# A change to a kernel

A Trainium2 kernel in Tile. Each change is traced through the code before it is run; then its result is given, and at the end why.

## The inputs

From the reference program:

~~~python
D_MODEL = 1024
BATCH = 1
SEQ = 512
DEPTH = 1
DEC_BATCH = 8
DEC_SEQ = 8
PAST_LEN = 4096
PAGE_SIZE = 128
SSM_INNER = D_MODEL
SSM_HEAD_DIM = 64
SSM_HEADS = SSM_INNER // SSM_HEAD_DIM
SSM_GROUPS = 2
SSM_STATE = 128
SSM_CONV = 4
SSM_CHUNK = 64
SSM_CONV_DIM = SSM_INNER + 2 * SSM_GROUPS * SSM_STATE
ML_HEADS = 4
ML_V_DIM = D_MODEL // ML_HEADS
ML_QK_DIM = ML_V_DIM // 2
ML_INNER = ML_HEADS * ML_V_DIM
ML_QK_WIDTH = ML_HEADS * ML_QK_DIM
ML_CHUNK = 64
MIX_WIDTH = SSM_INNER + ML_INNER
IN_WIDTH = SSM_INNER + SSM_CONV_DIM + SSM_HEADS + 2 * ML_QK_WIDTH + ML_INNER + 2 * ML_HEADS + ML_INNER
N_MEM = 256
X_HEADS = 4
X_HEAD_DIM = D_MODEL // X_HEADS
X_WIDTH = X_HEADS * X_HEAD_DIM
FFN_HIDDEN = ((8 * D_MODEL + 3 * 256 - 1) // (3 * 256)) * 256
EPS = 1e-6
kernel_name = 'hymba_ssd_mlstm_memxattn_step'
~~~

## The kernel

This version passes the check below. Parts that the changes do not touch are left out, as marked.

~~~python
from contextlib import ExitStack
import ml_dtypes
import numpy as np
import concourse.bacc as bacc
import concourse.bass as bass
import concourse.tile as tile
from concourse import mybir
from concourse.bass_utils import run_bass_kernel_spmd
F32 = mybir.dt.float32
F32R = mybir.dt.float32r
BF16 = mybir.dt.bfloat16
AF = mybir.ActivationFunctionType
ALU = mybir.AluOpType
AX = mybir.AxisListType
PSUM = bass.MemoryType.PSUM
P = 128
T = 576
# ... lines 18 to 20 left out
KT = 8
# ... lines 22 to 94 left out
def build(nc, tc, ctx, I, O):
    V, A, G, S, TE = nc.vector, nc.scalar, nc.gpsimd, nc.sync, nc.tensor
    mm = TE.matmul
    cp = ctx.enter_context(tc.tile_pool(name="const", bufs=1))
    wp = ctx.enter_context(tc.tile_pool(name="weights", bufs=1))
    big = ctx.enter_context(tc.tile_pool(name="big", bufs=1))
# ... lines 101 to 106 left out
    def SL(slot, name, dt=F32, shape=(P, KT, T)):
        return big.tile(list(shape), dt, name=name, tag="s%d" % slot, bufs=1)
# ... lines 109 to 134 left out
            raw = wp.tile([P, 1024], F32, name="raw", tag="raw", bufs=2)
# ... lines 136 to 139 left out
        hi, lo = [(pool or wp).tile([P, 1024], F32R, name=k, tag=k, bufs=NWX if pool else 3) for k in ("whi", "wlo")]
# ... lines 141 to 148 left out
    def split(hi, lo, src, eng=None):
        A.copy(hi, src)
        (eng or V).tensor_tensor(lo, src, hi.bitcast(F32), op=ALU.subtract)
# ... lines 152 to 169 left out
    pows, ssq_mm, rops, rows = [], [], [], []
    def rstd_cols(ssq, chunks, name, d=1024.0, alloc=None):
# ... lines 172 to 186 left out
        V.tensor_tensor(a, y, y, op=ALU.mult)
        V.scalar_tensor_tensor(a, a, -0.5, v, op0=ALU.mult, op1=ALU.mult)
        rops.append(V.scalar_tensor_tensor(r, a, 1.5, y, op0=ALU.add, op1=ALU.mult))
# ... lines 190 to 202 left out
        s = pool.tile([P, w], F32, name=name, tag="ssq", bufs=2)
        return s
    def add_sq(pool, ssq, src, j, w=T, eng=None, t0=0, q=None):
# ... lines 206 to 209 left out
                q = pool.tile([P, T if w > 320 else 320], F32, name="sq", tag="sq", bufs=2)
# ... lines 211 to 218 left out
    ml = stv.enter_context(tc.tile_pool(name="ml", bufs=1, reuse_waits="tile"))
# ... lines 220 to 241 left out
    wi = [[wp.tile([P, 1024], F32R, name=k, tag=k, bufs=3) for k in ("whi", "wlo")] for _ in range(2)]
    raws = [wp.tile([P, 1024], F32, name="raw", tag="raw", bufs=2) for _ in range(2)]
# ... lines 244 to 269 left out
    st = ExitStack()
    sp = st.enter_context(tc.tile_pool(name="startp", bufs=1, reuse_waits="tile"))
    ssqx = sp.tile([P, 640], F32, name="ssqx")
    G.memset(ssqx[:, T:640], 1.0)
    with tc.high_priority(offset=300), tc.issue_after(uhk.ins), tc.issue_after(ulk.ins):
# ... lines 275 to 279 left out
    with tc.issue_after(stop.ins), tc.high_priority(offset=300):
# ... lines 281 to 287 left out
    with tc.issue_after(last[0].ins), tc.issue_after(last[1].ins):
        w3 = split_w(I["win"][4], cut=1024)
    ps0.append([BP("ps_in")[:, :256], None])
    stop = gemm(ps0[3][0], [(*w3, KT)], U, UL, 0, 256)
    with tc.issue_after(stop.ins), tc.high_priority(offset=300):
        rstd_rows(rx, CHUNKS, rxb)
    st.close()
    def in_tile(i, evac, cut=CUT):
        if i < 5:
            for (t0, n), ps in zip(HALVES, ps0[i - 1]):
                if ps is None:
# ... lines 299 to 302 left out
        else:
            with tc.issue_after(pows[0].ins), tc.issue_after(rops[0].ins):
                w = split_w(I["win"][i], cut=cut, acc=True)
# ... lines 306 to 310 left out
    bcp = stb.enter_context(tc.tile_pool(name="bcp", bufs=1, reuse_waits="tile"))
# ... lines 312 to 314 left out
    gp_ = stgp.enter_context(tc.tile_pool(name="gates", bufs=1, reuse_waits="tile"))
# ... lines 316 to 321 left out
    def gate_tile():
        with tc.issue_after(rops[0].ins):
            hi, lo = split_w(I["win"][0], cut=1024)
        h3, l3 = [w.rearrange("p (k c) -> p k c", c=P) for w in (hi, lo)]
        V.tensor_copy(h3[:, :, 64:104], l3[:, :, 0:40])
        for t0, n in HALVES:
            ps = GP("ps_in")[:, :n]
            for k in range(KT):
                mm(ps[0:104, :], h3[:, k, 0:104], U(k, t0, n), start=k == 0, stop=k == KT - 1, skip_group_check=True)
                mm(ps[0:40, :], h3[:, k, 0:40], UL(k, t0, n), start=False, stop=k == KT - 1, skip_group_check=True)
# ... lines 332 to 335 left out
            A.activation(xc, xc, AF.Identity, bias=gb[0:40, :], scale=C32("sgn")[0:40, :])
    st = ExitStack()
    cv = st.enter_context(tc.tile_pool(name="conv", bufs=1, reuse_waits="tile"))
    convo = cv.tile([P, 12, 27], F32, name="convo")
    cst = cv.tile([P, 12, NB, 3], F32, name="cst")
    S.dma_start(cst, I["convst"])
    def conv_tile(j, dst):
# ... lines 343 to 356 left out
        A.activation(ac[:, 0:600], cb[:, 0:600], AF.Identity, scale=PAR("convw", 4 * j), bias=PAR("convb", j))
# ... lines 358 to 363 left out
    qk = SL(1, "qk")
# ... lines 365 to 375 left out
    st.close()
# ... lines 377 to 379 left out
    S.dma_start(rmask, I["rmask"])
# ... lines 381 to 385 left out
    A.activation(e1, e1, AF.Exp, scale=-1.0)
    pl = row("pl", 36)
    V.tensor_scalar(pl, e1, L1P[9], None, op0=ALU.mult)
    for k in range(8, -1, -1):
        V.scalar_tensor_tensor(pl, pl, L1P[k], e1, op0=ALU.add, op1=ALU.mult)
    V.scalar_tensor_tensor(pl, x36, 0.0, pl, op0=ALU.max, op1=ALU.add)
# ... lines 392 to 394 left out
    V.tensor_tensor_scan(cum, rmask, la, 0.0, op0=ALU.mult, op1=ALU.add)
    r4 = slice(32, 36)
    r1 = row("r1", 100)
    with tc.issue_after(pows[0].ins):
        G.memset(r1, 0.0)
    A.copy(r1[0:16, :], cum[0:16, :])
    A.copy(r1[32:48, :], pl[0:16, :])
    i2, mrw, mp = row("i2"), row("mrw", tag="xg"), row("mp", tag="pl")
    l2, gpr = row("l2", tag="e1"), row("gpr", tag="rmask")
    G.tensor_copy(l2[r4, :], la[r4, :])
    G.memset(l2[r4, TP:T:8], NEG)
# ... lines 406 to 409 left out
    V.tensor_tensor_scan(mrw[r4, :], l2[r4, :], i2[r4, :], 0.0, op0=ALU.add, op1=ALU.max)
# ... lines 411 to 415 left out
    V.tensor_tensor(sx[r4, :], cum[r4, :], mrw[r4, :], op=ALU.subtract)
    V.tensor_tensor(sx[r4, :], sx[r4, :], mp[r4, :], op=ALU.add)
    V.tensor_tensor(gpr[r4, :], ig[r4, :], cum[r4, :], op=ALU.subtract)
    V.tensor_tensor(gpr[r4, :], gpr[r4, :], mp[r4, :], op=ALU.subtract)
    r2 = row("r2", 4, tag="i2")
    A.copy(r1[64:68, :], gpr[r4, :])
    A.copy(r1[96:100, :], sx[r4, :])
    A.copy(r2, mrw[r4, :])
    V.tensor_copy(cdup, cum[0:16, TP:T].unsqueeze(1).to_broadcast([16, 2, TS]))
    A.copy(mrow, r2[:, TP:T])
    btt, d1t = row("btt", 48, BF16, tag="ig"), row("d1t", 48, tag="e1")
    for st_, src, n in ((cumst, cum[0:16, :], 16), (sxst, sx[r4, :], 4)):
# ... lines 428 to 432 left out
        V.tensor_tensor(d1, src, bt, op=ALU.subtract)
        V.tensor_copy(bt, d1)
        A.copy(st_[32:32 + n, :], bt)
        V.tensor_tensor(d1, d1, bt, op=ALU.subtract)
        A.copy(st_[64:64 + n, :], d1)
    with tc.high_priority(offset=1000):
        psc = MP("ps_ct")
        for c in range(4):
            TE.transpose(psc[:, c * 104:c * 104 + 100], r1[:, c * P:(c + 1) * P], ident[0:100, 0:100])
            TE.transpose(psc[:, c * 104 + 100:c * 104 + 104], r2[:, c * P:(c + 1) * P], ident[0:4, 0:4])
        A.copy(CT[:, 0:4, :], psc[:, 0:416].rearrange("p (c k) -> p c k", c=4))
        psc = MP("ps_ct2")
        TE.transpose(psc[:TS, 0:100], r1[:, TP:T], ident[0:100, 0:100])
        TE.transpose(psc[:TS, 100:104], r2[:, TP:T], ident[0:4, 0:4])
# ... lines 447 to 450 left out
        V.tensor_tensor(wend[:, 0:4, :], en[:, :, 0:16], CT[:, 0:4, 0:16], op=ALU.subtract)
# ... lines 452 to 456 left out
        V.tensor_tensor(wend[:TS, 4, :], pse[:TS, 0:16], CT[:TS, 4, 0:16], op=ALU.subtract)
# ... lines 458 to 462 left out
        A.activation(expnm, CT[:, 0:4, 100:104], AF.Exp, scale=-1.0)
        V.tensor_scalar(ncum, CT[:, 0:4, 0:16], -1.0, None, op0=ALU.mult)
    S.dma_start(O["mo"][:, 0:1], r2[:, 511:512])
    S.dma_start(O["mo"][:, 1:9], r2[:, 519:576:8])
    stgp.close()
    y = xs
    st = ExitStack()
    sd = st.enter_context(tc.tile_pool(name="ssd", bufs=1, reuse_waits="tile"))
    maskp4 = C16("maskp").unsqueeze(1).to_broadcast([P, 4, P])
    def ssd_prompt(g):
# ... lines 473 to 485 left out
        for c in range(4):
# ... lines 487 to 492 left out
            xdt.append(xd)
# ... lines 494 to 504 left out
            hs.append(h)
        S.dma_start(O["ssmp"][:, g * 512:(g + 1) * 512], hs[4].rearrange("p h k -> p (h k)"))
        for j in range(4):
# ... lines 508 to 510 left out
            for k in range(2):
# ... lines 512 to 520 left out
                lms.append(lm)
# ... lines 522 to 540 left out
    def stacks(pool, a, b, hb, nb=1):
# ... lines 542 to 547 left out
        V.tensor_tensor(sa_[l, :], a[r, :], sa_[r, :].bitcast(F32), op=ALU.subtract)
        A.copy(sb_[r, :], b[r, :])
        V.tensor_tensor(sb_[o, :], b[r, :], sb_[r, :].bitcast(F32), op=ALU.subtract)
# ... lines 551 to 553 left out
    sd = st2.enter_context(tc.tile_pool(name="ssds", bufs=1, side="right", reuse_waits="tile"))
# ... lines 555 to 579 left out
    for g in range(2):
# ... lines 581 to 587 left out
        V.tensor_tensor(lm, pb3[:TS], CT[:TS, 4, 8 * g:8 * g + 8].unsqueeze(2).to_broadcast([TS, 8, TS]), op=ALU.subtract)
        G.tensor_tensor(lm, lm, masks8, op=ALU.add)
# ... lines 590 to 607 left out
    for b in range(4):
        hns = [sd.tile([P, 16, 64], F32, name="h0", tag="t4", bufs=3) for _ in range(2)]
        for hb in range(2):
            S.dma_start(hns[hb], I["h0"][4 * hb + b])
# ... lines 612 to 617 left out
        for hb in range(2):
            bb, hn, (bst, xst) = 4 * hb + b, hns[hb], hbs[hb]
            bm = sd.tile([96, 256], F32R, name="bm", tag="bm", bufs=1)
            A.activation(bm, bst.bitcast(F32), AF.Copy, scale=C32("bmask")[:96, b:b + 1])
# ... lines 622 to 637 left out
    st.close()
    stb.close()
    zp = stv.enter_context(tc.tile_pool(name="zp", bufs=1, reuse_waits="tile"))
    for j in range(1, 8):
        qk_tile(j)
    vt4 = SL(2, "vt4", F32, (P, 4, 4, 258))
# ... lines 644 to 669 left out
    def v_evac(h):
        def ev(c, ps):
            if c < 4:
                for i in range(2):
                    A.activation(vt4[:, c + i, h, 0:256], ps[:, 256 * i:256 * i + 256], AF.Copy, scale=rx[:, c + i:c + i + 1])
            else:
                A.copy(vts[:TS, h, 0:256], ps[TS:P, 0:256])
                V.tensor_tensor(vts[:TS, h, 0:256], vts[:TS, h, 0:256], ps[:TS, 0:256], op=ALU.add)
                A.activation(vts[:TS, h, 0:256], vts[:TS, h, 0:256], AF.Copy, scale=rx[:TS, 4:5])
        return ev
    for h in range(4):
        gemm_tok(I["wv"][h], U, UL, CHUNKS, v_evac(h), True)
    st = ExitStack()
    mp_ = st.enter_context(tc.tile_pool(name="mlp", bufs=1, reuse_waits="tile"))
# ... lines 684 to 691 left out
        V.tensor_tensor(d, d, ex, op=ALU.max)
# ... lines 693 to 696 left out
        V.tensor_tensor(v, d, d, op=ALU.mult)
        V.tensor_tensor(v, v, ss, op=ALU.mult)
        V.tensor_scalar(v, v, 1.0 / 256.0, EPS, op0=ALU.mult, op1=ALU.add)
        G.tensor_tensor(yy, v, C32("nhalf")[:, :n4], op=ALU.pow)
        V.tensor_tensor(a, yy, yy, op=ALU.mult)
        V.scalar_tensor_tensor(a, a, -0.5, v, op0=ALU.mult, op1=ALU.mult)
        V.scalar_tensor_tensor(a, a, 1.5, yy, op0=ALU.add, op1=ALU.mult)
        V.tensor_tensor(a, a, d, op=ALU.mult)
# ... lines 705 to 721 left out
        V.tensor_tensor(dm, dm, pss, op=ALU.mult)
# ... lines 723 to 754 left out
    ms = st2.enter_context(tc.tile_pool(name="mls", bufs=1, side="right", reuse_waits="tile"))
# ... lines 756 to 765 left out
    G.tensor_tensor(ds_, ds_, masks4, op=ALU.add)
# ... lines 767 to 782 left out
    for hb in range(2):
# ... lines 784 to 789 left out
        for b in range(4):
            bb = 4 * hb + b
            c0 = ms.tile([P, 4, 258], F32, name="c0", tag="t4", bufs=3)
            S.dma_start(c0, I["c0"][bb])
# ... lines 794 to 797 left out
            A.activation(km, kst.bitcast(F32), AF.Copy, scale=C32("bmask")[:96, b:b + 1])
# ... lines 799 to 813 left out
        A.activation(ex, psx[:, 0:1], AF.Exp, scale=-1.0)
# ... lines 815 to 822 left out
    st.close()
    def tmp():
        return ml.tile([P, 512], F32, name="tmp", tag="tmp", bufs=2)
    def z_evac(j):
        def ev(t0, n, ps):
            t = tmp()[:, 0:n]
            V.tensor_tensor(ps, ps, rxb[:, t0:t0 + n], op=ALU.mult)
            A.activation(t, ps, AF.Tanh, scale=0.5)
            V.scalar_tensor_tensor(t, t, 1.0, ps, op0=ALU.add, op1=ALU.mult)
            yj = y[:, j, t0:t0 + n]
            V.scalar_tensor_tensor(yj, t, 0.5, yj, op0=ALU.mult, op1=ALU.mult)
            add_sq(None, ssqg[j // 4], yj, j % 4, n, t0=t0, q=t)
        return ev
    ssqg = [zp.tile([P, 640], F32, name="ssqg%d" % g) for g in range(2)]
    for g in range(2):
        G.memset(ssqg[g][:, T:640], 1.0)
    for j in range(8):
        in_tile(21 + j, z_evac(j))
    big0 = ctx.enter_context(tc.tile_pool(name="big0", bufs=1, side="right", reuse_waits="tile"))
    def SL0(name, dt=F32R):
        return big0.tile([P, KT, T], dt, name=name, tag="s0", bufs=1)
# ... lines 844 to 849 stand in the diff
        gn_rc[g] = ssqg[g], rstd_cols([ssqg[g]], CHUNKS, "rg%d" % g, 512.0, GP)
    def gn_apply(g):
        rb, rc = gn_rc[g]
        rb = rb[:, 0:T]
# ... lines 854 to 867 stand in the diff
    mixm_l = SL(4, "mixm_l", F32R)
    ogs = ml.tile([P, KT, TS], F32, name="ogs")
    def og_evac(j):
        def ev(t0, n, ps):
            t = tmp()[:, 0:n]
            V.tensor_tensor(t, ps, rxb[:, t0:t0 + n], op=ALU.mult)
            A.activation(t, t, AF.Tanh, scale=0.5)
            hm = qk[:, 4 * (j % 2) + j // 2, t0:t0 + 256]
            V.scalar_tensor_tensor(hm, t[:, 0:256], 1.0, hm, op0=ALU.add, op1=ALU.mult)
            if t0:
                G.tensor_copy(ogs[:, j, :], t[:, 256:320])
        return ev
    GN = {0: lambda: gn_stats(0), 1: lambda: gn_stats(1), 2: lambda: gn_apply(0), 4: lambda: gn_apply(1)}
# ... lines 881 to 889 left out
    ph = ctx.enter_context(tc.tile_pool(name="rows", bufs=1, reuse_waits="tile"))
    spb.close()
    pn.append(ctx.enter_context(tc.tile_pool(name="pn", bufs=1, space=PSUM, reuse_waits="tile")))
    def ssq_tile(name):
        ssq = ph.tile([P, 640], F32, name=name, tag="ssq", bufs=2)
# ... lines 895 to 905 left out
    def pre_parts(i, x, h_, l_, gain, js=range(8)):
        t0, n = HALVES[i]
        c = slice(t0, t0 + n)
        for j in js:
            A.activation(h_[:, j, c], x[:, j, c], AF.Copy, scale=PAR(gain, j))
            V.scalar_tensor_tensor(l_[:, j, c], x[:, j, c], PAR(gain, j), h_[:, j, c].bitcast(F32),
                                   op0=ALU.mult, op1=ALU.subtract)
    def pre_sums(i, x, ssq, js=range(8)):
        t0, n = HALVES[i]
        for j in js:
            add_sq(ph, ssq, x[:, j, t0:t0 + n], j, n, t0=t0)
# ... lines 917 to 919 left out
        rstd_rows(rc, HCHUNKS[i], rb, B1)
        return rc
    def rb_tile(name):
        return ph.tile([P, T], F32, name=name, tag="rb", bufs=2)
    recent = {}
    def weights(key, src, n=1024, pool=None, cut=CUT, acc=False):
        for kept in recent.values():
            for k, w in kept:
                if k == key:
                    return w
        kept = recent.setdefault(pool, [])
        kept.append((key, split_w(src, n, cut, acc, pool)))
        if len(kept) > (NWX if pool else 3):
            kept.pop(0)
        return kept[-1][1]
    f = SL(5, "f_mix")
    st = ExitStack()
    at = st.enter_context(tc.tile_pool(name="attn", bufs=1, reuse_waits="tile"))
    PRE = [("xo", 0), ("xo", 1), ("g", 0), ("u", 0), ("g", 1), ("u", 1), ("g", 2), ("u", 2), ("g", 4), ("g", 5), ("u", 4),
           ("u", 5)]
    pre = dr.tile([P, len(PRE), 1024], F32, name="pre")
    evs, ahead = [], []
    def presplit(n):
        while ahead:
            n_, c, t_ = ahead.pop(0)
            h_ = at.tile([P, 1024], F32R, name="preh", tag="prh", bufs=1)
            with tc.issue_after(evs[-1].ins):
                A.copy(h_[:, c], t_[:, c])
            V.tensor_tensor(t_[:, c], t_[:, c], h_[:, c].bitcast(F32), op=ALU.subtract)
            G.dma_start(pre[:, n_, c], t_[:, c])
        for _ in range(n):
            n_ = turns.pop(0)
            k, j = PRE[n_]
            c = slice(512 if j == 5 else 0, 1024)
            t_ = at.tile([P, 1024], F32, name="prel", tag=("pr", "prl", "mv")[n_ % 3], bufs=1)
# ... lines 955 to 961 stand in the diff
        def __init__(s, j):
            s.j = j
            s.r1 = wp.tile([P, 1024], F32, name="raw", tag="raw", bufs=2)
# ... lines 965 to 985 stand in the diff
            fh, fl = ((s.h1, s.l1), (s.h2, s.l2), (s.h3, s.l3), (s.h4, s.l4))[w // 2]
            c0 = 4 * (w % 2)
            for k in range(4):
                c = slice((c0 + k) * P, (c0 + k + 1) * P)
                mm(ps, fh[:, c], b[0][:, k, :], start=start and k == 0, stop=False, skip_group_check=True)
                mm(ps, fh[:, c], b[1][:, k, :], start=False, stop=False, skip_group_check=True)
                m = mm(ps, fl[:, c], b[0][:, k, :], start=False, stop=k == 3, skip_group_check=True)
            return m
        def out(s, a, i):
            return f[:, s.j + a, EH[i]]
        def keep(s, a, i, ps):
# ... lines 997 to 1021 stand in the diff
            hm, g_ = qk[:, 4 * (j % 2) + j // 2, EH[i]], ghalf[:, j:j + 1]
# ... lines 1023 to 1054 stand in the diff
            V.scalar_tensor_tensor(memh[:, 1, k, :], memraw[:, k, :], PAR("g_mem", k), memh[:, 0, k, :].bitcast(F32),
                                   op0=ALU.mult, op1=ALU.subtract)
            add_sq(ph, ssqm, memraw[:, k, :], k, 256)
    rmem = {}
    def memory_norm():
        rmem[0] = rstd_cols([ssqm], CHUNKS[:2], "rmem", alloc=B1)
        rstd_rows(rmem[0], CHUNKS[:2], rmem_b, B1)
    def o2_evac(j):
        def ev(t0, n, ps):
            fj = f[:, j, t0:t0 + n]
            V.tensor_tensor(fj, fj, ps, op=ALU.add)
            add_sq(ph, ssq, fj, j, n, t0=t0)
            evs.append(A.activation(fj, fj, AF.Copy, scale=PAR("g_pmix", j)))
        return ev
    def out2(j, i):
        return gemm2([(*weights(("o", j), I["wout"][j, 1], cut=1024), KT)], act(mixm_h), act(mixm_l), o2_evac(j), "ps_o2", [i])
    rb, rb2 = rb_tile("po_rb"), rb_tile("p2_rb")
    ssq2 = ssq_tile("ssq2")
    def wm_split(i):
        split_w(I["wmk"][6 + i] if i < 2 else I["wmv"][3][:, i - 2, :], to=wm[i])
    def chain2(i, js):
# ... lines 1076 to 1086 stand in the diff
            S.dma_start(memraw[:, k:k + 2, :], I["memT"][:, k:k + 2, :])
    out2(0, 1)
    out2(1, 1)
    presplit(2)
    wmh, wml = SL0("wmh").rearrange("p k t -> p (k t)"), SL(2, "wml", F32R).rearrange("p k t -> p (k t)")
    wm = [(wmh[:, 1024 * i:1024 * i + 1024], wml[:, 1024 * i:1024 * i + 1024]) for i in range(4)]
    wm_split(0)
    wm_split(1)
    for j in range(2, 4):
        out2(j, 1)
        out2(j, 0)
        presplit(2 * (j < 3))
        memory(range(4 * j - 8, 4 * j - 4))
        wm_split(j)
    memory_norm()
    x = SL(1, "x1")
    S.dma_start(x[:, 0:4, :], I["xT"][:, 0:4, :])
    S.dma_start(x[:, 4:8, :], I["xT"][:, 4:8, :])
    for j in range(4, 8):
        out2(j, 1)
    m = out2(7, 0)
    with tc.issue_after(m.ins):
        rc = rstd_cols([ssq], HCHUNKS[1], "po1", alloc=B0)
    m = out2(6, 0)
    with tc.issue_after(m.ins):
        rstd_rows(rc, HCHUNKS[1], rb, B0)
    u2h = SL(3, "u2h", F32R)
    u2l = SL(4, "u2l", F32R)
    chain2(1, range(0, 4))
    out2(5, 0)
# ... lines 1117 to 1123 stand in the diff
    def mem_key(h, ws=None):
        mk = aq.tile([P, 2, 2, 256], F32R, name="mk", tag="mk", bufs=1)
        mo = aq.tile([P, 2, 256], F32, name="mko", tag="mo", bufs=2)
        for kk in range(2):
            ps = GP("ps_mk")[:, 0:256]
            m = gemm(ps, [(*(ws[kk] if ws else split_w(I["wmk"][2 * h + kk])), KT)], mem_act(0), mem_act(1), 0, 256)
            V.tensor_tensor(mo[:, kk, :], ps, rmem_b, op=ALU.mult)
            split(mk[:, 0, kk, :], mk[:, 1, kk, :], mo[:, kk, :], None if ws else G)
        S.dma_start(O["mk"][:, 2 * h:2 * h + 2, :], mo)
        return (mk, m) if ws else mk
    def mem_value(h, ws=None):
        mv = at.tile([P, 2, 2, 256], F32R, name="mv", tag="mv", bufs=1)
        mo = aq.tile([P, 2, 256], F32, name="mvo", tag="mo", bufs=2)
        def ev(_, ps):
            for c in range(2):
                A.activation(mo[:, c, :], ps[:, c * 256:(c + 1) * 256], AF.Copy, scale=rmem[0][:, c:c + 1])
            split(mv[:, 0], mv[:, 1], mo)
            S.dma_start(O["mv"][:, :, h * 256:(h + 1) * 256], mo)
        m = gemm_tok(I["wmv"][h], mem_act(0), mem_act(1), CHUNKS[:2], ev, units=ws)
        return (mv, m) if ws else mv
    qh = SL0("qh")
    ql = SL(2, "ql", F32R)
    qsm = aq.tile([P, 8, TS], F32, name="qsm")
    def xq(j, i):
        return gemm2([(*weights(("xq", j), I["wxq"][j], cut=1024 if i else CUT), KT)], act(u2h), act(u2l), q_evac(j), "ps_xq", [i])
    def q_evac(j):
        def ev(t0, n, ps):
            c = slice(t0, t0 + 256)
            A.copy(qh[:, j, c], ps[:, 0:256])
            V.tensor_tensor(ql[:, j, c], ps[:, 0:256], qh[:, j, c].bitcast(F32), op=ALU.subtract)
# ... lines 1154 to 1157 left out
    scol = aq.tile([P, 4], F32, name="scol")
    nscol = aq.tile([P, 4], F32, name="nscol")
# ... lines 1160 to 1162 left out
    def attn_scores(h, mk):
        pr = at.tile([P, 4, 256], F32, name="pr", tag="pr", bufs=1)
        mx = aq.tile([P, 4], F32, name="mx", tag="mx", bufs=2)
        sm = aq.tile([P, 4], F32, name="sm", tag="sm", bufs=2)
        for tp in range(2):
# ... lines 1168 to 1179 left out
            for t2 in range(2):
                t = 2 * tp + t2
                A.activation(pr[:, t, :], pss[:, t2 * 256:(t2 + 1) * 256], AF.Exp, scale=scol[:, t:t + 1],
# ... lines 1183 to 1188 left out
    def attn_values(h, pr, mv):
        prh = at.tile([P, 2, 512], F32R, name="prh", tag="prh", bufs=1)
        prl = at.tile([P, 2, 512], F32R, name="prl", tag="prl", bufs=1)
        for m in range(2):
# ... lines 1193 to 1195 left out
            split(prh[:, m, :], prl[:, m, :], pst)
        for dv in range(2):
# ... lines 1198 to 1204 left out
            split(oh[:, j, 0:TP], ol[:, j, 0:TP], pso)
    kv = [s5[:, 1024 * i:1024 * i + 1024] for i in range(3)]
    turn = [0]
    def cached(src):
        t_ = kv[turn[0] % len(kv)].rearrange("p (h m) -> p h m", h=4)
        turn[0] += 1
        S.dma_start(t_, src)
        return t_
    def pick(dst, hb, src, lhs, name):
        for pair in range(2):
            ps = (B0, B1)[pair](name)
            for b2 in range(2):
                b = 2 * pair + b2
                o = ps[:, 256 * b2:256 * b2 + 256]
                for d in range(2):
                    t_ = cached(src[4 * hb + b, :, d])
                    for h in range(4):
                        mm(o[32 * h:32 * h + 32, :], lhs(h, d), t_[:, h, :], start=d == 0, stop=d == 1,
# ... lines 1223 to 1230 left out
    def attn_samples_k(hb):
        pr, pt = s5[:, 3072 + 256 * hb:3328 + 256 * hb], s5[:, 3584 + 256 * hb:3840 + 256 * hb]
        pick(pr, hb, I["kc"], lambda h, d: qsm[:, 2 * h + d, 32 * hb:32 * hb + 32], "ps_sa")
        mx = aq.tile([P, 1], F32, name="mxs")
        sm = aq.tile([P, 1], F32, name="sms")
        V.reduce_max(mx, pr, axis=AX.X)
        V.tensor_scalar(mx, mx, -1.0 / 16.0, None, op0=ALU.mult)
        A.activation(pr, pr, AF.Exp, scale=1.0 / 16.0, bias=mx, accum_out=sm)
        V.reciprocal(sm, sm)
        V.tensor_scalar(pr, pr, sm, None, op0=ALU.mult)
# ... lines 1241 to 1244 left out
    def attn_samples_v(hb):
        pt, ot = s5[:, 3584 + 256 * hb:3840 + 256 * hb], s5[:, 4096 + 256 * hb:4352 + 256 * hb]
        tt = slice(TP + 32 * hb, TP + 32 * hb + 32)
        pick(ot, hb, I["vc"], lambda h, m: pt[:, m * P + 32 * h:m * P + 32 * h + 32], "ps_os")
# ... lines 1249 to 1255 left out
        V.tensor_tensor(ol4, p4, oh4.bitcast(F32), op=ALU.subtract)
# ... lines 1257 to 1259 left out
    mv, m = mem_value(3, wm[2:])
# ... lines 1261 to 1292 left out
        pr = attn_scores(h, mk)
# ... lines 1294 to 1301 left out
    st.close()
    bx = ctx.enter_context(tc.tile_pool(name="bx", bufs=1, reuse_waits="tile"))
    wxs = ExitStack()
    wx = wxs.enter_context(tc.tile_pool(name="wx", bufs=1, reuse_waits="tile"))
    f = SL(4, "f_xo")
    ssq = ssq_tile("ssqxo")
    def xo(j, i, pool=None):
        t0, n = EHALVES[i]
        ps, w = GP("ps_xo")[:, :n], weights(("xo", j), I["wxo"][j], pool=pool, cut=1024)
        def step(k0, k1):
# ... lines 1312 to 1314 left out
            add_sq(ph, ssq, ps, j if i == 0 else XO1.index(j), n, t0=t0)
            return m, A.activation(f[:, j, t0:t0 + n], ps, AF.Copy, scale=PAR("g_postx", j))
        return step
    u3h = SL(3, "u3h", F32R)
    u3l = SL(5, "u3l", F32R)
# ... lines 1320 to 1328 left out
    def at_(p, fn, *a):
        plan.append((p, len(plan), lambda: fn(*a)))
    W, B = {}, {}
    def load(key, src):
        W[key] = wp.tile([P, 1024], F32, name="raw", tag="raw", bufs=2)
        S.dma_start(W[key], src)
    def cast(key, low, pool=None):
        hi, lo = [(pool or wp).tile([P, 1024], F32R, name=k, tag=k, bufs=NWX if pool else 3) for k in ("whi", "wlo")]
# ... lines 1337 to 1341 left out
    def low3(u):
        hi, lo = w3[:, 2 * u, :], w3[:, 2 * u + 1, :]
        V.tensor_tensor(lo, W["gu"[u], 3], hi.bitcast(F32), op=ALU.subtract)
        W["gu"[u], 3] = hi, lo
    def product(key, bank, i, k, xh, xl, order=None):
        t0, n = EHALVES[i]
        if k == 0:
            B[key, i] = bank[0]("ps_" + bank[1])[:, :n]
# ... lines 1350 to 1362 left out
        V.tensor_tensor(a, y, y, op=ALU.mult)
        V.scalar_tensor_tensor(a, a, -0.5, v, op0=ALU.mult, op1=ALU.mult)
        V.scalar_tensor_tensor(r, a, 1.5, y, op0=ALU.add, op1=ALU.mult)
# ... lines 1366 to 1382 left out
        V.tensor_tensor(c, c, o, op=ALU.add)
# ... lines 1384 to 1393 left out
    def low(i, j):
        V.tensor_tensor(u3l[:, j, E[i]], f[:, j, E[i]], u3h[:, j, E[i]].bitcast(F32), op=ALU.subtract)
# ... lines 1396 to 1405 left out
    def xo_evac(n_, j):
        ps = B[("xo", j), 1]
        q = ph.tile([P, 320], F32, name="sq", tag="sq", bufs=2)[:, :288]
        A.activation(q if n_ else ssq[:, E[1]], ps, AF.Square)
        A.activation(f[:, j, E[1]], ps, AF.Copy, scale=PAR("g_postx", j))
# ... lines 1411 to 1415 left out
    for n_, j in enumerate(XO1):
# ... lines 1417 to 1432 left out
    H = []
# ... lines 1434 to 1437 left out
    def hidden(j, i):
        if not H:
            H.extend((SL0("hh0"), SL(2, "hl0", F32R)))
        split(H[0][:, j, E[i]], H[1][:, j, E[i]], ct[:, (j + i) % 2, :])
# ... lines 1442 to 1460 left out
    for n_, (key, p) in enumerate(order):
        src = I[{"xo": "wxo", "g": "wgate", "u": "wup"}[key[0]]][key[1]]
# ... lines 1463 to 1469 left out
    def minus(out, a, b):
        V.tensor_tensor(out, a, b, op=ALU.subtract)
    blocks = {}
    def parts(n_):
        k = 5 if n_ < 3 else 1
        if k not in blocks:
            blocks[k] = bx.tile([P, 16, 288], F32R, name="b5", tag="b5") if k == 5 else SL(1, "b1", F32R, (P, 16, 288))
        return [blocks[k][:, 4 * m:4 * m + 4, :] for m in ((2, 3), (0, 1), (0, 1), (2, 3))[n_ - 1]]
    def high(n_, src):
        A.copy(parts(n_)[0], src)
    def lows(n_, src):
        hi, lo = parts(n_)
        V.tensor_tensor(lo, src, hi.bitcast(F32), op=ALU.subtract)
    b11, b21, b22 = [[t_[:, 4 * k:4 * k + 4, c] for t_ in (u3h, u3l)] for k, c in ((0, E[0]), (1, E[0]), (1, E[1]))]
    for p, out, a, b in ((17.1, B11, B12, B11), (17.5, B12, B22, B12), (17.95, B22, B22, B11), (18.4, B21, B21, B22)):
        at_(p, minus, out, a, b)
    for n_, p, q, src in ((3, 17.95, 18.8, B12), (4, 18.85, 19.25, B21), (1, 21.05, 21.45, B11), (2, 21.5, 22.3, B22)):
# ... lines 1487 to 1491 left out
    def K3(t_):
        return t_.rearrange("p (k c) -> p k c", c=P)
    class Pair:
        def __init__(s, j, up, hh, hl):
            s.j, s.up, s.hh, s.hl = j, up, hh, hl
            s.src = I["wup" if up else "wgate"]
            s.r1 = wp.tile([P, 1024], F32, name="raw", tag="raw", bufs=2)
            S.dma_start(s.r1, s.src[j])
        def load(s):
            s.r2 = fp.tile([P, 1024], F32, name="rawx", tag="rawx", bufs=2)
            S.dma_start(s.r2, s.src[s.j + 1])
            s.l1 = fp.tile([P, 1024], F32R, name="wacc", tag="wacc", bufs=2)
            s.low(s.l1, s.r1, s.j)
        def low(s, out, raw, j, c=slice(0, 1024)):
            if ("gu"[s.up], j) in PRE:
                G.dma_start(out, pre[:, PRE.index(("gu"[s.up], j)), c])
            else:
                A.activation(out, raw, AF.Copy, scale=-1.0)
                G.dma_start(out, s.src[j, :, c], accum_op=ALU.add)
        def high1(s):
            s.h1 = wp.tile([P, 1024], F32R, name="whi", tag="whi", bufs=3)
            A.copy(s.h1, s.r1)
        def sums(s):
            V.tensor_tensor(sw[:, LB], s.r2[:, LA], s.r2[:, LB], op=ALU.add)
            V.tensor_tensor(sw[:, LA], sw[:, LB], s.r1[:, LA], op=ALU.subtract)
        def parts2(s):
            s.h2, s.l2 = [wp.tile([P, 1024], F32R, name=k, tag=k, bufs=3) for k in ("whi", "wlo")]
            split(s.h2, s.l2, sw)
        def diffs(s):
            V.tensor_tensor(s.r2[:, LA], s.r1[:, LA], s.r2[:, LA], op=ALU.subtract)
            V.tensor_tensor(s.r1[:, LB], s.r1[:, LB], sw[:, LA], op=ALU.subtract)
        def place3(s):
            s.h3, s.l3 = [wp.tile([P, 1024], F32R, name=k, tag=k, bufs=3) for k in ("whi", "wlo")]
            s.low(s.l3[:, LA], s.r2[:, LB], s.j + 1, LB)
        def parts3(s):
            s.h4, s.ls = [t_[:, 0:4, 288 + P * s.up:416 + P * s.up] for t_ in (u3h, u3l)]
            A.copy(s.h3, s.r2)
            V.tensor_tensor(s.ls, K3(s.r2[:, LA]), K3(s.h3[:, LA]).bitcast(F32), op=ALU.subtract)
        def parts4(s):
            split(s.h4, K3(s.l3[:, LB]), K3(s.r1[:, LB]))
        def factor(s, w):
            if w == 6:
                return s.h4, K3(s.l3[:, LB])
            t_ = [getattr(s, k + "123"[w // 2]) for k in "hl"]
            c = LB if w % 2 else LA
            return K3(t_[0][:, c]), s.ls if w == 4 else K3(t_[1][:, LA if w == 5 else c])
        def prepare(s):
            for step in (s.load, s.place3, s.high1, s.sums, s.parts2, s.diffs, s.parts3, s.parts4):
                step()
        def bank(s):
            return (MP if s.up else GP)("ps_u" if s.up else "ps_g")[:, :288]
        def mul(s, ps, w, b, start=True):
            fh, fl = s.factor(w)
            for k in range(4):
                wh, wl = fh[:, k, :], fl[:, k, :]
                mm(ps, wh, b[0][:, k, :], start=start and k == 0, stop=False, skip_group_check=True)
                mm(ps, wh, b[1][:, k, :], start=False, stop=False, skip_group_check=True)
                m = mm(ps, wl, b[0][:, k, :], start=False, stop=k == 3, skip_group_check=True)
            return m
        def done(s, a, i, ps, more=None):
            g = gates(s.j)[a][i]
            if not s.up:
                if more is not None:
                    V.tensor_tensor(g, ps, more, op=ALU.add)
                A.activation(g, ps if more is None else g, AF.Silu)
                return
            if more is not None:
                t_ = ct[:, 1, :]
                V.tensor_tensor(t_, ps, more, op=ALU.add)
                ps = t_
            V.tensor_tensor(g, g, ps, op=ALU.mult)
            k = (s.j + a) % 8
            split(s.hh[:, k, E[i]], s.hl[:, k, E[i]], g)
        def early(s):
            s.x, y = s.bank(), s.bank()
            s.mul(s.x, 0, b11)
            c = cc[:, 0:288]
            A.copy(c, s.x)
            s.mul(y, 1, b21)
            s.done(0, 0, y, c)
        def mid(s):
            s.mul(s.x, 2, parts(2), False)
            s.c2, c3 = ct[:, 0, :], cc[:, 288:576]
            s.ev2 = A.copy(s.c2, s.x)
            s.z = s.bank()
            s.mul(s.z, 3, parts(1))
            s.mul(s.x, 4, parts(3), False)
            s.ev3 = A.copy(c3, s.x)
            s.done(1, 1, s.z, c3)
        def late(s):
            s.mul(s.x, 5, parts(4), False)
            s.done(1, 0, s.x)
            s.mul(s.z, 6, b22, False)
            s.done(0, 1, s.z, s.c2)
    def pairs(js, hh, hl, last=None):
        for j in js:
            for up in range(2):
                if last and j == 4:
                    continue
                with tc.issue_after((pp[1].ev2 if up else pp[0].ev3).ins) if j == 6 else ExitStack():
                    p = Pair(j, up, hh, hl)
                    p.prepare()
                p.early()
                if last:
                    last.late()
                p.mid()
                last = p
        return last
    def down_part(c, nk, j, i, ps, w, k0, k1):
        t0, n = HALVES[i]
        return gemm(ps, [(*w, nk)], act(hh), act(hl), t0, n, k0, k1)
    def down_chunk(c, nk, order, last, w_of, evac):
# ... lines 1604 to 1608 left out
        for n_, (j, i) in enumerate(order[:3]):
            down_part(c, nk, j, i, get(j, i), w_of(j), 0, n1)
            if n_ == 0:
                last.late()
        for n_, (j, i) in enumerate(order):
# ... lines 1614 to 1623 left out
    for n_ in range(2):
        at_(14.0 + n_ / 10, lambda n_: pp.append(Pair(4, n_, *H)), n_)
    for p, n_, step in ((19.05, 0, "load"), (19.1, 1, "load"), (21.9, 0, "sums"), (22.05, 0, "high1"), (22.6, 0, "diffs"),
                        (23.0, 0, "place3"), (23.05, 0, "parts2"), (23.9, 1, "sums"), (24.1, 0, "parts3"),
                        (24.45, 0, "parts4"), (24.48, 0, "early"), (24.97, 1, "high1"), (25.0, 0, "mid"),
                        (25.4, 1, "diffs"), (26.05, 1, "parts2"), (26.48, 1, "early"), (27.5, 0, "late"),
                        (28.05, 1, "place3"), (28.1, 1, "parts3"), (28.45, 1, "parts4"), (28.5, 1, "mid")):
        at_(p, lambda n_, step: getattr(pp[n_], step)(), n_, step)
    plan.sort()
    with tc.manual_schedule(engines={TE.engine, A.engine, V.engine, G.engine, S.engine}):
# ... lines 1634 to 1637 left out
        fp = ctx.enter_context(tc.tile_pool(name="ffn", bufs=1, reuse_waits="tile"))
        gt = fp.tile([P, 8, 288], F32, name="gt")
        sw = fp.tile([P, 1024], F32, name="sw")
# ... lines 1641 to 1644 left out
    hh, hl = H
    f2 = SL(4, "f_ffn")
    for c, (js, ev) in enumerate((((4, 6), ev_first), ((8, 10, 12, 14), ev_add))):
        if c:
            hh, hl = SL0("hh%d" % c), SL(2, "hl%d" % c, F32R)
        last = pairs(js, hh, hl, None if c else pp[1])
        w_of = lambda j: weights(("d", j, c), I["wdown"][j, :, 1024 * c:1024 * c + 1024], cut=1024)
        down_chunk(c, 8, [(j, i) for j in range(8) for i in (1, 0)], last, w_of, ev)
    hh, hl = SL0("hh2"), SL(2, "hl2", F32R)
    last = pairs((16, 18, 20), hh, hl)
    wdh = SL(1, "wdh", F32R, (P, 6, 768))
    wdl = bx.tile([P, 16, 288], F32R, name="wdl", tag="b5").rearrange("p a b -> p (a b)").rearrange("p (j c) -> p j c", c=768)
    x2 = SL(3, "x2")
# ... lines 1658 to 1660 left out
    def w_of(j):
        if j not in kept:
            src = I["wdown"][j, :, 2048:2816]
            raw = fp.tile([P, 1024], F32, name="rawx", tag="rawx", bufs=2) if j % 2 else None
            kept[j] = split_w(src, 768, 768, raw=raw, to=None if j > 5 else (wdh[:, j, :], wdl[:, j, :]))
        return kept[j]
    def down_evac(n_, j, i, ps, m):
        t0, n = HALVES[i]
        fj = f2[:, j, t0:t0 + n]
        V.tensor_tensor(fj, fj, ps, op=ALU.add)
        e = add_sq(ph, ssqf, fj, n_, n, t0=t0)
        A.activation(fj, fj, AF.Copy, scale=PAR("g_postffn", j))
# ... lines 1673 to 1678 left out
    def root(name, terms, chunks):
        n, ps = len(chunks), B0("ps_ss")
        for c, (t0, _) in enumerate(chunks):
            for m, (t_, b) in enumerate(terms):
# ... lines 1683 to 1690 left out
        V.tensor_tensor(a, y, y, op=ALU.mult)
        V.scalar_tensor_tensor(a, a, -0.5, v, op0=ALU.mult, op1=ALU.mult)
        V.scalar_tensor_tensor(r, a, 1.5, y, op0=ALU.add, op1=ALU.mult)
# ... lines 1694 to 1704 left out
        V.tensor_tensor(fj, fj, tail[j], op=ALU.add)
        if j:
            squares[j] = ph.tile([P, 320], F32, name="sq", tag="sq", bufs=2)[:, :256]
        A.activation(squares[j] if j else ssqf[:, 0:256], fj, AF.Square)
        A.activation(fj, fj, AF.Copy, scale=PAR("g_postffn", j))
# ... lines 1710 to 1714 left out
        V.tensor_tensor(c, c, o, op=ALU.add)
# ... lines 1716 to 1728 left out
    parts = [(c, d) for c in range(2) for d in range(2)]
# ... lines 1730 to 1735 left out
    def x_rows(i):
        if i % 2 == 0:
            xr.append(wp.tile([P, 2, 4, P], F32, name="raw", tag="raw", bufs=2))
# ... lines 1739 to 1745 left out
        V.scalar_tensor_tensor(o, ft[i], rc, o, op0=ALU.mult, op1=ALU.add)
# ... lines 1747 to 1749 left out
        (A if i in (1, 3) else S).dma_start(O["y0"][c, :, 4 * d:4 * d + 4, :], xt[i][0])
# ... lines 1751 to 1835 left out
    mv = r["mv"].transpose(1, 0, 2).reshape(1, 1, 256, 4, 256)
# ... lines 1837 to 1848 left out
def kernel(**inputs):
    arrays = pack(inputs)
    nc = bacc.Bacc("TRN2", target_bir_lowering=False, num_devices=1)
    I = {k: nc.dram_tensor(k, v.shape, mybir.dt.from_np(v.dtype), kind="ExternalInput").ap() for k, v in arrays.items()}
# ... lines 1853 to 1858 left out
~~~

## The check

Each version is built for the chip and then run in the instruction-level simulator with its race detector on. The run must end, and the outputs must be finite and agree with the reference within bounds. A version can fail by a data race, a semaphore race, a deadlock, NaN or inf, wrong values, a read of memory that it has not written, or a refusal by the build. The simulator fills memory that was never written with NaN and refuses most reads of bytes that still belong to an earlier tile. Tile gives a tile its slot at its first write; tiles of one tag take their slots in the order in which the code first writes them, while other ready work may be reordered; a deadlock over slots is found when the kernel is built. The race detector takes semaphore waits and drains, with what follows from them, as order. Queue order serves between TensorE's matmuls and transposes, except in the row-tile case below; on another engine it does not order a compute instruction's write after an earlier compute instruction's read, whatever the distance. It also counts as data races, when nothing orders them, two engines on one PSUM bank and 32-partition quadrant, reads included; two matmuls from different row tiles of one tiling mode into one bank and quadrant; and two Pool instructions in which different Q7 cores both read or both write the same 16 partitions, the cores being counted from each operand's start partition. A wait on an engine's compute instruction covers its earlier compute instructions. Most reads of SBUF or PSUM bytes last written under another tensor's name are refused, padding included.

## Change 1, to the kernel above

~~~diff
--- before.py
+++ after.py
@@ -844,6 +844,7 @@
     wk = ExitStack()
     wq = wk.enter_context(tc.tile_pool(name="wq", bufs=1, side="right", reuse_waits="tile"))
     mixs_h = SL0("mixs_h")
+    traw = SL(2, "traw")
     mixs_l = SL(2, "mixs_l", F32R)
     gn_rc = {}
     def gn_stats(g):
@@ -854,14 +855,17 @@
         rstd_rows(rc, CHUNKS, rb, GP)
         for j in range(4 * g, 4 * g + 4):
             V.scalar_tensor_tensor(y[:, j, :], y[:, j, :], PAR("g_ssm", j), rb, op0=ALU.mult, op1=ALU.mult)
-        if g == 0:
-            split(*ablock(0, 0), Y[0][0])
-            G.tensor_tensor(Y[0][0], Y[0][1], Y[0][0], op=ALU.subtract)
-            split(*ablock(0, 1), Y[0][0])
+        if g:
+            G.tensor_tensor(Y[0][1], Y[1][1], Y[0][1], op=ALU.subtract)
+            for (k, i), a, b, op in (((1, 0), Y[0][1], Y[0][0], ALU.add), ((0, 1), Y[1][1], None, ALU.subtract),
+                                     ((1, 1), Y[1][0], None, ALU.subtract)):
+                G.tensor_tensor(raw_block(k, i), a, raw_block(1, 0) if b is None else b, op=op)
     EH = [slice(t0, t0 + n) for t0, n in EHALVES]
     Y = [[y[:, 4 * k:4 * k + 4, c] for c in EH] for k in range(2)]
     def ablock(k, i):
         return [t_[:, 4 * k:4 * k + 4, EH[i]] for t_ in (mixs_h, mixs_l)]
+    def raw_block(k, i):
+        return traw[:, 4 * k:4 * k + 4, EH[i]]
     def cblock(k, i):
         return [t_[:, 4 * k:4 * k + 4, EH[i]] for t_ in (mixm_h, mixm_l)]
     mixm_h = SL(3, "mixm_h", F32R)
@@ -955,7 +959,6 @@
             G.dma_start(t_[:, c], I[{"xo": "wxo", "g": "wgate", "u": "wup"}[k]][j][:, c])
             ahead.append((n_, c, t_))
     turns = list(range(len(PRE)))
-    memh = at.tile([P, 2, KT, 256], F32R, name="memhl")
     rmem_b = at.tile([P, 256], F32, name="rmem_b")
     ssqm, ssq = ssq_tile("ssqm"), ssq_tile("ssqo")
     class Mix:
@@ -965,21 +968,21 @@
             s.r2 = wq.tile([P, 1024], F32, name="rawx", tag="rawx", bufs=2)
             for m, r in enumerate((s.r1, s.r2)):
                 loads.append(S.dma_start(r, I["wout"][j + m, 0]))
-            s.h1, s.l1 = s.parts()
+            s.h1, s.l1 = s.parts(wp, 3)
             split(s.h1, s.l1, s.r1)
             t_ = wq.tile([P, 1024], F32, name="sw", tag="sw")
             G.tensor_tensor(t_[:, QB], s.r2[:, QA], s.r2[:, QB], op=ALU.add)
             G.tensor_tensor(t_[:, QA], t_[:, QB], s.r1[:, QA], op=ALU.subtract)
-            s.h2, s.l2 = s.parts()
+            s.h2, s.l2 = s.parts(wq, 2)
             split(s.h2, s.l2, t_)
             G.tensor_tensor(s.r2[:, QA], s.r1[:, QA], s.r2[:, QA], op=ALU.subtract)
-            s.h3, s.l3 = s.parts()
+            s.h3, s.l3 = s.parts(wp, 3)
             split(s.h3, s.l3, s.r2)
             G.tensor_tensor(s.r1[:, QB], s.r1[:, QB], t_[:, QA], op=ALU.subtract)
             s.h4, s.l4 = [wq.tile([P, 512], F32R, name=k, tag=k) for k in ("h4", "l4")]
             split(s.h4, s.l4, s.r1[:, QB])
-        def parts(s):
-            return [wp.tile([P, 1024], F32R, name=k, tag=k, bufs=3) for k in ("whi", "wlo")]
+        def parts(s, pool, bufs):
+            return [pool.tile([P, 1024], F32R, name=k, tag=k, bufs=bufs) for k in ("whi", "wlo")]
         def bank(s):
             return (MP if s.j % 4 else GP)("ps_o1")[:, :288]
         def mul(s, ps, w, b, start=True):
@@ -997,25 +1000,33 @@
             evs.append(A.copy(s.out(a, i), ps))
         def plus(s, a, i, ps):
             V.tensor_tensor(s.out(a, i), s.out(a, i), ps, op=ALU.add)
-        def early(s):
-            s.x, z = s.bank(), s.bank()
+        def first(s):
+            s.x = s.bank()
             s.mul(s.x, 0, ablock(0, 0))
             s.keep(0, 0, s.x)
-            s.mul(z, 1, ablock(1, 0))
+        def second(s):
+            z = s.bank()
+            s.mul(z, 1, cblock(1, 0))
             s.plus(0, 0, z)
-        def mid(s):
-            s.mul(s.x, 2, cblock(1, 0), False)
+        def third(s):
+            s.mul(s.x, 2, ablock(1, 0), False)
             s.keep(0, 1, s.x)
+        def fourth(s):
             s.z = s.bank()
             s.mul(s.z, 3, ablock(0, 1))
-            s.mul(s.x, 4, cblock(1, 1), False)
+        def fifth(s):
+            s.mul(s.x, 4, cblock(0, 1), False)
             s.keep(1, 1, s.x)
             s.plus(1, 1, s.z)
         def late(s):
-            s.mul(s.x, 5, cblock(0, 1), False)
+            s.mul(s.z, 6, cblock(1, 1), False)
+            s.plus(0, 1, s.z)
+            s.mul(s.x, 5, ablock(1, 1), False)
             s.keep(1, 0, s.x)
-            s.mul(s.z, 6, ablock(1, 1), False)
-            s.plus(0, 1, s.z)
+        def mid(s):
+            s.third()
+            s.fourth()
+            s.fifth()
     QA, QB = slice(0, 512), slice(512, 1024)
     def mixm(k, i):
         for j in range(4 * k, 4 * k + 4):
@@ -1023,32 +1034,37 @@
             h_, l_ = mixm_h[:, j, EH[i]], mixm_l[:, j, EH[i]]
             A.activation(h_, hm, AF.Copy, scale=g_)
             V.scalar_tensor_tensor(l_, hm, g_, h_.bitcast(F32), op0=ALU.mult, op1=ALU.subtract)
-    split(*ablock(1, 0), Y[1][0])
-    V.tensor_tensor(Y[0][0], Y[1][1], Y[0][0], op=ALU.subtract)
-    split(*cblock(1, 0), Y[0][0])
-    G.tensor_tensor(Y[1][0], Y[1][0], Y[0][0], op=ALU.subtract)
-    V.tensor_tensor(Y[0][1], Y[1][1], Y[0][1], op=ALU.subtract)
-    split(*cblock(1, 1), Y[0][1])
-    pr_ = [Mix(0)]
-    pr_[0].early()
-    split(*cblock(0, 1), Y[1][0])
-    split(*ablock(1, 1), Y[1][1])
-    pr_.append(Mix(2))
-    pr_[1].early()
+    split(*ablock(0, 0), Y[0][0])
+    ms_ = [Mix(0)]
+    ms_[0].first()
+    split(ablock(1, 0)[0], ablock(1, 0)[1], raw_block(1, 0))
+    ms_.append(Mix(2))
+    ms_[1].first()
+    ms_[0].third()
+    split(ablock(0, 1)[0], ablock(0, 1)[1], raw_block(0, 1))
+    ms_[1].third()
+    ms_[0].fourth()
+    split(*cblock(1, 0), Y[1][0])
+    split(*cblock(0, 1), Y[0][1])
+    ms_[1].fourth()
+    ms_[0].second()
+    split(*cblock(1, 1), Y[1][1])
+    ms_[1].second()
+    split(ablock(1, 1)[0], ablock(1, 1)[1], raw_block(1, 1))
     presplit(2)
-    pr_[0].mid()
-    pr_[0].late()
-    pr_[1].mid()
+    ms_[0].fifth()
+    ms_[0].late()
+    ms_[1].fifth()
     mixm(0, 0)
     for n_ in (2, 3):
         presplit(2)
-        pr_.append(Mix(2 * n_))
-        pr_[n_].early()
-        pr_[n_ - 1].late()
-        pr_[n_].mid()
+        ms_.append(Mix(2 * n_))
+        ms_[n_].first()
+        ms_[n_].second()
+        ms_[n_ - 1].late()
+        ms_[n_].mid()
     presplit(2)
     mixm(1, 0)
-    mixm(1, 1)
     def memory(ks):
         for k in ks:
             A.activation(memh[:, 0, k, :], memraw[:, k, :], AF.Copy, scale=PAR("g_mem", k))
@@ -1076,11 +1092,14 @@
         for j in js:
             post_add(i, f, x, rb, [j], False)
             pre_parts(i, x, u2h, u2l, "g_prex", [j])
+    ms_[3].late()
+    mixm(0, 1)
+    mixm(1, 1)
     out2(0, 0)
-    pr_[3].late()
     out2(1, 0)
-    mixm(0, 1)
     wk.close()
+    aq = st.enter_context(tc.tile_pool(name="attn2", bufs=1, reuse_waits="tile"))
+    memh = aq.tile([P, 2, KT, 256], F32R, name="memhl")
     memraw = SL(1, "memraw", F32, (P, KT, 256))
     for k in range(0, 8, 2):
         with tc.issue_after(loads[-1].ins):
@@ -1117,7 +1136,6 @@
     chain2(1, range(4, 8))
     out2(4, 0)
     rc2 = {}
-    aq = st.enter_context(tc.tile_pool(name="attn2", bufs=1, reuse_waits="tile"))
     s5 = SL(5, "kva", F32, (P, 4608))
     def mem_act(i):
         return lambda k, t0, n: memh[:, i, k, t0:t0 + n]
~~~

### Trace

1. The hunks, in order.
- Hunk 1 adds `traw = SL(2, "traw")`, F32 [128, 8, 576], tag `s2` of pool `big`, `bufs=1`, just before `mixs_l = SL(2, "mixs_l", F32R)`.
- Hunk 2: `gn_apply(0)` loses its splits. `gn_apply(1)` gains four GpSimd ops, one in place on `Y[0][1]` and three into `raw_block`, a view of `traw`.
- Hunk 3 removes `memh` from pool `at`.
- Hunk 4: `s.h2, s.l2` come from pool `wq` (tags `whi`/`wlo`, `bufs=2`); `h1`, `h3` stay in `wp` with `bufs=3`.
- Hunk 5: `early`/`mid` become `first` to `fifth`; the activation blocks given to w = 1, 2, 4, 5 and 6 change; `late` is reordered.
- Hunk 6: new order of splits and products for `Mix(0)` and `Mix(2)`; three splits read `raw_block` and write `ablock`; `mixm(1, 1)` leaves.
- Hunk 7: `ms_[3].late()`, `mixm(0, 1)`, `mixm(1, 1)` stand before `out2(0, 0)`; `aq` opens after `wk.close()` and holds `memh`.
- Hunk 8 removes the later opening of `aq`.

2. Hunk 1, the slot. `SL` is `big.tile(list(shape), dt, name=name, tag="s%d" % slot, bufs=1)`, so tag `s2` has one slot. Each tile is 8 × 576 × 4 = 18432 bytes per partition. The order of tenants is `vt4`, `traw`, `mixs_l`, later `wml`. A tile gets the slot at its first write, and the slot is released only after all accessors of the earlier tile. Question: is every access of `traw` finished before `mixs_l` needs the slot? Steps 3 to 5 collect the accesses.

3. Writes of `traw`. `GN` maps 4 to `gn_apply(1)`; the loop that calls it lies in lines 881 to 889, left out, ahead of hunk 6. With g = 1 the three trips run:
- (k, i) = (1, 0): `raw_block(1, 0)` = `traw[:, 4:8, EH[0]]` = `Y[0][1] + Y[0][0]`. This is the first write and takes slot `s2` from `vt4`, whose readers belong to the mLSTM stage that closed earlier.
- (0, 1): `traw[:, 0:4, EH[1]]` = `Y[1][1] - raw_block(1, 0)`.
- (1, 1): `traw[:, 4:8, EH[1]]` = `Y[1][0] - raw_block(1, 0)`.
All operands are F32 in SBUF over 128 partitions from partition 0, which GpSimd may touch, and each Q7 core keeps its own 16 partitions. Every block read later was written under the name `traw`. These ops are legal.

4. First write of `mixs_l`. The splits inside `gn_apply(0)` are gone, so the first writer is `split(*ablock(0, 0), Y[0][0])` in hunk 6. Its second line, `V.tensor_tensor(lo, src, hi.bitcast(F32), op=ALU.subtract)`, writes `mixs_l[:, 0:4, EH[0]]`. It comes after the writes of `traw` in code order, so `mixs_l` is the next tenant and this instruction waits for the release of `traw`.

5. Readers of `traw`. There are three splits: `split(ablock(1, 0)[0], ablock(1, 0)[1], raw_block(1, 0))`, and the same for (0, 1) and (1, 1). In each, `lo` is `mixs_l[:, 4k:4k+4, EH[i]]` and `src` is `traw[:, 4k:4k+4, EH[i]]`. The VectorE subtract therefore reads `traw` and writes `mixs_l` in one instruction. It is an accessor of `traw`, so the release of `traw` waits for it. It also writes `mixs_l`, so it cannot run before `mixs_l` has a slot. The only slot of `s2` is the one `traw` holds. The blocks coincide byte for byte, which shows an in-place intent, but the two names are two tiles of one tag with one buffer. The cycle is: slot for `mixs_l` → release of `traw` → subtract of the (1, 0) split → slot for `mixs_l`. Reordering of ready work cannot break it, since both ends sit in one instruction. No printed line aliases the two tiles or raises `bufs`. This is a deadlock over slots, certain on every schedule and found at build.

6. If the cycle were absent, the read of `traw` at (1, 0) after `mixs_l` had the slot would be of a block that `mixs_l` had not yet written. That read lies behind the build, and is not reached.

7. Arithmetic. Write a = Y[0][0], b = Y[1][0], c = Y[0][1], d = Y[1][1] after normalisation. The old blocks: w0 with a, w1 with b, w2 with d − (c − a), w3 with c − a, w4 with d − c, w5 with b − (d − c + a), w6 with d. The new blocks: `Y[0][1]` = d − c; `raw_block(1, 0)` = d − c + a goes to w2 through `ablock(1, 0)`; `raw_block(0, 1)` = d − (d − c + a) = c − a goes to w3; `cblock(0, 1)` = d − c goes to w4; `raw_block(1, 1)` = b − (d − c + a) goes to w5 through `ablock(1, 1)`; `cblock(1, 0)` = b goes to w1; `cblock(1, 1)` = d goes to w6. All seven match. `keep(0, 0)` precedes `plus(0, 0)` and `keep(0, 1)` precedes the `plus(0, 1)` in `late`. The algebra holds.

8. Reuse of `mixm_h`/`mixm_l`. `mixm(0, 0)` writes block (0, 0), which no product uses. `mixm(1, 0)` overwrites `cblock(1, 0)` after `ms_[3].second()`, its last reader. `mixm(0, 1)` and `mixm(1, 1)` follow `ms_[3].late()`, which reads `cblock(1, 1)`; `cblock(0, 1)` was last read in `ms_[3].mid()`. Program order is right, and Tile tracks these write-after-read pairs within one tile.

9. Weight slots. In `wp`, three slots per tag: h1(0), h3(0), h1(2) fill them. h3(2) needs h1(0), whose last read is `ms_[0].second()` (w = 1). That needs `cblock(1, 0)` and a bank, neither of which depends on h3(2) by data; in code order it precedes `ms_[1].fifth()`, the first product reading h3(2). In `wq`, h2(0) and h2(2) take two slots; h2(4) follows `ms_[0].fourth()`. `h4` has one slot: h4(2) waits for `ms_[0].late()`, and `ms_[1].late()` comes later. `sw` of `Mix(2)` waits only for ops of `Mix(0)`. The splits that stall stand early in code, but other ready work may be reordered ahead of them. No certain cycle appears here.

10. PSUM. `Mix(0)` uses `GP` for x, the `fourth` z and the `second` z, three live tiles; `Mix(2)` uses `MP` likewise. The `bufs` of those pools are left out. The `second` z is freed by `plus(0, 0, z)` at once, while x and `s.z` live to `late`. With fewer than three buffers this would be a second slot cycle, of the same kind as step 5.

11. Space. `wq` grows by 2 tags × 2 × 4096 = 16384 bytes per partition. `memh` is 2 × 8 × 256 × 4 = 16384 bytes and leaves `at` for `aq`, which opens after `wk.close()`. Where `at` and `wq` are both open, the total is level. `aq` now opens earlier but still after `wq` is gone; its total cannot be formed from the printed lines. `memh` is bound before `memory(...)` is first called, in the loop `for j in range(2, 4)`.

12. Weighing. The algebra, the block reuse and the operand rules close. Space is level where `at` and `wq` are both open, and the PSUM count is open. The one certain fault is step 5: a VectorE instruction reads `traw` and writes `mixs_l`, two tiles sharing the single slot of tag `s2`. The forecast is that the build reports a deadlock over slot `s2` and the simulator never starts.

Verdict before the run: it deadlocks (chance of passing: 4 in 100).

### Result

The version deadlocked.

~~~text
DeadlockException: Deadlock detected!
Tile mixs_l_4265 (needed by I-4887, InstTensorTensor from kernel.py::151) is waiting for a slot of tag 's2' of pool 'big' (bufs=1); all of that tag's slots are held by traw_4264.
Tile rawx_5268 (needed by I-5270, InstDMACopy from kernel.py::970) is waiting for a slot of tag 'rawx' (without tag= or offset=, a tile's tag is its name) of pool 'wq' (bufs=2); all of that tag's slots are held by rawx_4930, rawx_5137.
Tile raw_5267 (needed by I-5269, InstDMACopy from kernel.py::970) is waiting for a slot of tag 'raw' (without tag= or offset=, a tile's tag is its name) of pool 'weights' (bufs=2); all of that tag's slots are held by raw_4929, raw_5136.
Tile whi_4945 (needed by I-4947, InstTensorCopy from kernel.py::150) is waiting for a slot of tag 'whi' (without tag= or offset=, a tile's tag is its name) of pool 'weights' (bufs=3); all of that tag's slots are held by whi_4892, whi_4904, whi_4933.
Tile h4_4950 (needed by I-4952, InstTensorCopy from kernel.py::150) is waiting for a slot of tag 'h4' (without tag= or offset=, a tile's tag is its name) of pool 'wq' (bufs=1); all of that tag's slots are held by h4_4909.
Tile prel_5134 (needed by I-5135, InstDMACopy from kernel.py::959) is waiting for a slot of tag 'pr' of pool 'attn' (bufs=1); all of that tag's slots are held by prel_5058.
Tile prel_5263 (needed by I-5264, InstDMACopy from kernel.py::959) is waiting for a slot of tag 'prl' of pool 'attn' (bufs=1); all of that tag's slots are held by prel_5060.
Tile prel_5265 (needed by I-5266, InstDMACopy from kernel.py::959) is waiting for a slot of tag 'mv' of pool 'attn' (bufs=1); all of that tag's slots are held by prel_5132.
Tile ssq2_5408 (needed by I-5409, InstMemset from kernel.py::899) is waiting for a slot of tag 'ssq' of pool 'rows' (bufs=2); all of that tag's slots are held by ssqm_4882, ssqo_4884.
[cut]
~~~

## Trying a fix

Step 5 found this: `mixs_l_4265` waits at I-4887, from line 151 in `split`, for the single `s2` slot held by `traw_4264`. Raw blocks need storage inside `mixs_l`; spare whole slots are not evident. The other printed waits follow; the message is cut.

~~~diff
--- before.py
+++ after.py
@@ -845,5 +845,4 @@
     wq = wk.enter_context(tc.tile_pool(name="wq", bufs=1, side="right", reuse_waits="tile"))
     mixs_h = SL0("mixs_h")
-    traw = SL(2, "traw")
     mixs_l = SL(2, "mixs_l", F32R)
     gn_rc = {}
@@ -866,5 +865,5 @@
         return [t_[:, 4 * k:4 * k + 4, EH[i]] for t_ in (mixs_h, mixs_l)]
     def raw_block(k, i):
-        return traw[:, 4 * k:4 * k + 4, EH[i]]
+        return mixs_l[:, 4 * k:4 * k + 4, EH[i]].bitcast(F32)
     def cblock(k, i):
         return [t_[:, 4 * k:4 * k + 4, EH[i]] for t_ in (mixm_h, mixm_l)]
~~~

One tile now holds `s2`, so the cycle is gone. GpSimd writes full F32 bits through the view, and each subtract overwrites exactly the elements it reads; Tile orders accesses within one tile. `traw` took the same bytes, so space is unchanged. Risks are a refusal of F32 writes into an F32R tile, and waits hidden until now: the `whi` and `h4` slots or the unprinted PSUM counts. By data dependence, none of these closes a cycle. Chance of passing: 77 in 100.

The patched version was refused by the build.

~~~text
DOES NOT COMPILE: [INTERNAL_ERROR] [NCC_INLA001] Unhandled exception with message: === BIR verification failed ===
Reason: Instruction output is consumed by FP32r matmult I-4914 but is not rounded to FP32r
Instruction: I-4660
Opcode: TensorTensor
Instruction Source: (TensorTensor: I-4660)Source Kernel "kernel:"File "kernel.py",line 861
Output index: 0
Argument AP:
Access Pattern: [[4608,128],[576,4],[1,288]]
Offset: 2304
Memory Location: {mixs_l_4264}@SB<0,53088>(128x18432)#Internal DebugInfo: <mixs_l_4264||[128, 8, 576]>
[cut]
~~~

### A second try, on top of the first

The slot cycle is gone, but the first patch fell short: its F32 view put unrounded words into a matmul operand. I-4660, line 861, is a TensorTensor writing `mixs_l_4264` at offset 2304 = 4 × 576, four rows of 288: `raw_block(1, 0)`. The message has matmul I-4914 consume it as FP32r; the in-place rounding of that block does not satisfy the verifier. The other two `raw_block` writes repeat the slip; the message is cut. The raw sums need storage that no FP32r matmul reads. `Y` supplies it once each block's original is split: the (1, 0) sum in `Y[0][0]`, (0, 1) in `Y[0][1]`, (1, 1) in `Y[1][0]`. So the three GpSimd operations move behind those splits, and the `cblock(0, 1)` split moves forward. No further tile is needed.

~~~diff
--- before.py
+++ after.py
@@ -857,7 +857,4 @@
         if g:
             G.tensor_tensor(Y[0][1], Y[1][1], Y[0][1], op=ALU.subtract)
-            for (k, i), a, b, op in (((1, 0), Y[0][1], Y[0][0], ALU.add), ((0, 1), Y[1][1], None, ALU.subtract),
-                                     ((1, 1), Y[1][0], None, ALU.subtract)):
-                G.tensor_tensor(raw_block(k, i), a, raw_block(1, 0) if b is None else b, op=op)
     EH = [slice(t0, t0 + n) for t0, n in EHALVES]
     Y = [[y[:, 4 * k:4 * k + 4, c] for c in EH] for k in range(2)]
@@ -865,5 +862,5 @@
         return [t_[:, 4 * k:4 * k + 4, EH[i]] for t_ in (mixs_h, mixs_l)]
     def raw_block(k, i):
-        return mixs_l[:, 4 * k:4 * k + 4, EH[i]].bitcast(F32)
+        return {(1, 0): Y[0][0], (0, 1): Y[0][1], (1, 1): Y[1][0]}[k, i]
     def cblock(k, i):
         return [t_[:, 4 * k:4 * k + 4, EH[i]] for t_ in (mixm_h, mixm_l)]
@@ -1035,4 +1032,5 @@
             V.scalar_tensor_tensor(l_, hm, g_, h_.bitcast(F32), op0=ALU.mult, op1=ALU.subtract)
     split(*ablock(0, 0), Y[0][0])
+    G.tensor_tensor(raw_block(1, 0), Y[0][1], Y[0][0], op=ALU.add)
     ms_ = [Mix(0)]
     ms_[0].first()
@@ -1041,9 +1039,11 @@
     ms_[1].first()
     ms_[0].third()
+    split(*cblock(0, 1), Y[0][1])
+    G.tensor_tensor(raw_block(0, 1), Y[1][1], raw_block(1, 0), op=ALU.subtract)
     split(ablock(0, 1)[0], ablock(0, 1)[1], raw_block(0, 1))
     ms_[1].third()
     ms_[0].fourth()
     split(*cblock(1, 0), Y[1][0])
-    split(*cblock(0, 1), Y[0][1])
+    G.tensor_tensor(raw_block(1, 1), Y[1][0], raw_block(1, 0), op=ALU.subtract)
     ms_[1].fourth()
     ms_[0].second()
~~~

Every printed write of `mixs_l` is again a rounding split, and no tile is added. With a, b, c, d as in step 7, `Y` yields d − c + a, then c − a, then b − (d − c + a), each after its old content was split, so the products keep their operands. The risk is a longer life of `y`: if `f` takes its slot, the first `keep` waits for the last split, which depends on no product. PSUM counts stay unprinted. Chance of passing: 85 in 100.

The patched version passed the check.

The run confirms that the splits and products complete with the raw sums kept in `Y`, in the simulator only, as it was not run on a chip. The patch cures the fault: no printed tile claims `s2` between `vt4` and `mixs_l`, and each printed writer of `mixs_l` rounds. It gives up forming the three raw blocks in `gn_apply(1)`; each sum now waits for the split of what it overwrites. Whether `f` follows `y` in a slot stays a guess at left-out lines.

## Why change 1 failed

The rule that decides the case is the builder's: a tile takes its slot at its first write, and the holder is released only after all its accessors. With one buffer, an instruction that reads the holder and writes its successor can never be placed. Before the change `mixs_l` followed `vt4` in `s2`, and no printed line uses both.

The first try met a second rule, which the change itself had not broken. In that refusal the build asked that an output consumed by an FP32r matmul be rounded to FP32r by the instruction that writes it. A later rounding write over the same bytes was not accepted there. No printed matmul reads `Y`; its values are split before they reach one.

On a chip. The build stops while the instructions are being ordered, so no program exists and nothing reaches a chip.

The trace in hindsight. Step 5 decided it. The sizes recount as 18432 bytes for `traw` and for `mixs_l`, 16384 for the growth of `wq` and 16384 for `memh`; the seven blocks of step 7 match. Step 2 is false where it gives 18432 bytes to each tenant: `vt4`, of shape `(P, 4, 4, 258)`, takes 16512, which changes nothing in the cycle. Steps 3, 10 and 11 rested on left-out lines (the `GN` loop, the PSUM `bufs`, the space totals). The deadlock message settles step 3: `traw` held the slot first. The patched version keeps the weight tags of step 9, the bank use of step 10 and the pools of step 11, and it passed, so none of these hid a second slot cycle or ran out of space there; the PSUM `bufs` themselves stay unprinted. Step 10 is too strong in calling fewer than three buffers a cycle of the kind of step 5: in the printed lines `late` of `Mix(0)` does not depend by data on the `second` z, so that z could wait until `late` frees a bank. Without `traw`, step 6's read cannot arise. The in-place intent that step 5 saw in the coinciding blocks could not be served by an F32 view of `mixs_l`; `Y` gave the raw sums storage apart from `mixs_l` instead.

To carry over. When a change adds a tile under an existing tag with `bufs=1`, list its accessors and check that none writes, or depends on a write of, the next tile of that tag. In-place work needs one tile, not two names on one slot, and for raw F32 values that tile should not be an FP32r matmul operand.
